# Attention pipeline: two probability buffers instead of three, the transposed-probability copies divided between ScalarE and VectorE by head, and a pipeline one cycle shorter

A Trainium2 kernel in raw Bass, reviewed for correctness before it was run.

## The reference

~~~python
import math
import jax, jax.numpy as jnp
from jax import lax
import numpy as np
D_MODEL = 1024
BATCH = 1
SEQ = 2048
DEPTH = 1
DEC_BATCH = 1
DEC_SEQ = 64
PAST_LEN = 512
CHUNK = 64
N_BAND_PAST = 8
BAND_PAST = N_BAND_PAST * CHUNK
N_HEADS_A = 8
HEAD_DIM = 64
D_ATTN = N_HEADS_A * HEAD_DIM
MAX_REL = 256
N_REL = 2 * MAX_REL + 1
D_RNN = 512
N_RNN_BLOCKS = 8
RNN_BLOCK = D_RNN // N_RNN_BLOCKS
CONV_W = 4
RG_C = 8.0
D_FF = 2816
FFN_CONV_W = 3
EPS = 1e-6
NEG_INF = -1e30
D_IN = 3 * D_ATTN + 2 * D_RNN + 2 * D_MODEL
SPLIT_POINTS = (D_ATTN, 2 * D_ATTN, 3 * D_ATTN, 3 * D_ATTN + D_RNN,
                3 * D_ATTN + 2 * D_RNN, 3 * D_ATTN + 2 * D_RNN + D_MODEL)
kernel_name = "hybrid_chunk_band_rglru_convffn_step"
def rmsnorm(x, g):
    xf = x.astype(jnp.float32)
    y = xf * lax.rsqrt(jnp.mean(xf * xf, axis=-1, keepdims=True) + EPS)
    return (y * g.astype(jnp.float32)).astype(x.dtype)
def adaln(c, w, b):
    m = jax.nn.silu(c) @ w + b
    return jnp.split(m, 3, axis=-1)
def modulate(x, g, shift, scale):
    return rmsnorm(x, g) * (1 + scale[:, None, :]) + shift[:, None, :]
def causal_dwconv(x, prev, w, b):
    width = w.shape[0]
    T = x.shape[1]
    xp = jnp.concatenate([prev, x], axis=1)
    y = b + sum(xp[:, j:j + T] * w[j] for j in range(width))
    return y, xp[:, xp.shape[1] - (width - 1):]
def band_bias(table, n_q, n_past, n_k):
    rel = n_past + jnp.arange(n_q)[:, None] - jnp.arange(n_k)[None, :]
    idx = jnp.clip(rel, -MAX_REL, MAX_REL) + MAX_REL
    return jnp.transpose(table[idx], (2, 0, 1))
def band_attend(q, kb, vb, bias, key_valid):
    s = jnp.einsum('bnthd,bnmhd->bnhtm', q, kb).astype(jnp.float32) * (HEAD_DIM ** -0.5)
    s = s + bias.astype(jnp.float32)[None, None]
    s = jnp.where(key_valid[None, :, None, None, :], s, NEG_INF)
    p = jax.nn.softmax(s, axis=-1).astype(vb.dtype)
    return jnp.einsum('bnhtm,bnmhd->bnthd', p, vb)
def mixer_a_prompt(q, k, v, table):
    B, S, H, dh = q.shape
    nc = S // CHUNK
    nb = N_BAND_PAST + 1
    pad = jnp.zeros((B, BAND_PAST, H, dh), k.dtype)
    kc = jnp.concatenate([pad, k], axis=1).reshape(B, nc + N_BAND_PAST, CHUNK, H, dh)
    vc = jnp.concatenate([pad, v], axis=1).reshape(B, nc + N_BAND_PAST, CHUNK, H, dh)
    idx = jnp.arange(nc)[:, None] + jnp.arange(nb)[None, :]
    kb = kc[:, idx].reshape(B, nc, nb * CHUNK, H, dh)
    vb = vc[:, idx].reshape(B, nc, nb * CHUNK, H, dh)
    valid = jnp.repeat(idx >= N_BAND_PAST, CHUNK, axis=1)
    bias = band_bias(table, CHUNK, BAND_PAST, nb * CHUNK)
    o = band_attend(q.reshape(B, nc, CHUNK, H, dh), kb, vb, bias, valid)
    rows = min(BAND_PAST, S)
    return o.reshape(B, S, H * dh), k[:, S - rows:], v[:, S - rows:]
def mixer_a_sample(q, k, v, past_k, past_v, table):
    B, T, H, dh = q.shape
    P = past_k.shape[1]
    kk = jnp.concatenate([past_k, k], axis=1)[:, None]
    vv = jnp.concatenate([past_v, v], axis=1)[:, None]
    valid = jnp.ones((1, P + T), dtype=bool)
    bias = band_bias(table, T, P, P + T)
    o = band_attend(q[:, None], kk, vv, bias, valid)[:, 0]
    return o.reshape(B, T, H * dh), k, v
def _lin_combine(left, right):
    a1, b1 = left
    a2, b2 = right
    return a1 * a2, a2 * b1 + b2
def rg_lru(x, h0, wa, ba, wx, bx, lam):
    B, T, _ = x.shape
    xb = x.reshape(B, T, N_RNN_BLOCKS, RNN_BLOCK)
    r = jax.nn.sigmoid((jnp.einsum('btni,nij->btnj', xb, wa).reshape(B, T, D_RNN) + ba).astype(jnp.float32))
    ig = jax.nn.sigmoid((jnp.einsum('btni,nij->btnj', xb, wx).reshape(B, T, D_RNN) + bx).astype(jnp.float32))
    log_a = -RG_C * r * jax.nn.softplus(-lam.astype(jnp.float32))
    a = jnp.exp(log_a)
    u = jnp.sqrt(-jnp.expm1(2.0 * log_a)) * (ig * x.astype(jnp.float32))
    u = u.at[:, 0].add(a[:, 0] * h0.astype(jnp.float32))
    _, hs = lax.associative_scan(_lin_combine, (a, u), axis=1)
    return hs.astype(x.dtype), hs[:, -1].astype(x.dtype)
def setup_inputs(seed: int = 0) -> dict:
    key = jax.random.key(seed)
    ks = iter(jax.random.split(key, 40))
    f32 = jnp.float32
    nrm = lambda shape, s: s * jax.random.normal(next(ks), shape, f32)
    a_rows = min(BAND_PAST, PAST_LEN)
    u = jax.random.uniform(next(ks), (DEPTH, D_RNN), f32, 0.9, 0.999)
    a0 = u ** (1.0 / RG_C)
    lam = jnp.log(a0) - jnp.log1p(-a0)
    return {
        "x_prompt": nrm((BATCH, SEQ, D_MODEL), 1.0),
        "x_sample": nrm((DEC_BATCH, DEC_SEQ, D_MODEL), 1.0),
        "c_prompt": nrm((BATCH, D_MODEL), 1.0),
        "c_sample": nrm((DEC_BATCH, D_MODEL), 1.0),
        "cache_k": nrm((DEPTH, DEC_BATCH, a_rows, N_HEADS_A, HEAD_DIM), 1.0),
        "cache_v": nrm((DEPTH, DEC_BATCH, a_rows, N_HEADS_A, HEAD_DIM), 1.0),
        "state_rnn_conv": nrm((DEPTH, DEC_BATCH, CONV_W - 1, D_RNN), 1.0),
        "state_rnn_h": nrm((DEPTH, DEC_BATCH, D_RNN), 0.5),
        "state_ffn_conv": nrm((DEPTH, DEC_BATCH, FFN_CONV_W - 1, 2 * D_FF), 1.0),
        "mod_mix_w": nrm((DEPTH, D_MODEL, 3 * D_MODEL), 0.5 * D_MODEL ** -0.5),
        "mod_mix_b": nrm((DEPTH, 3 * D_MODEL), 0.02),
        "norm_mix_g": 1.0 + nrm((DEPTH, D_MODEL), 0.05),
        "w_in": nrm((DEPTH, D_MODEL, D_IN), D_MODEL ** -0.5),
        "rel_bias_table": nrm((DEPTH, N_REL, N_HEADS_A), 0.2),
        "rnn_conv_w": nrm((DEPTH, CONV_W, D_RNN), CONV_W ** -0.5),
        "rnn_conv_b": nrm((DEPTH, D_RNN), 0.02),
        "rnn_gate_a_w": nrm((DEPTH, N_RNN_BLOCKS, RNN_BLOCK, RNN_BLOCK), RNN_BLOCK ** -0.5),
        "rnn_gate_a_b": nrm((DEPTH, D_RNN), 0.02),
        "rnn_gate_x_w": nrm((DEPTH, N_RNN_BLOCKS, RNN_BLOCK, RNN_BLOCK), RNN_BLOCK ** -0.5),
        "rnn_gate_x_b": nrm((DEPTH, D_RNN), 0.02),
        "rnn_lambda": lam,
        "w_branch": nrm((DEPTH, D_ATTN + D_RNN, D_MODEL), D_RNN ** -0.5),
        "w_out": nrm((DEPTH, D_MODEL, D_MODEL), D_MODEL ** -0.5),
        "mod_ffn_w": nrm((DEPTH, D_MODEL, 3 * D_MODEL), 0.5 * D_MODEL ** -0.5),
        "mod_ffn_b": nrm((DEPTH, 3 * D_MODEL), 0.02),
        "norm_ffn_g": 1.0 + nrm((DEPTH, D_MODEL), 0.05),
        "ffn_up_w": nrm((DEPTH, D_MODEL, 2 * D_FF), D_MODEL ** -0.5),
        "ffn_conv_w": nrm((DEPTH, FFN_CONV_W, 2 * D_FF), FFN_CONV_W ** -0.5),
        "ffn_conv_b": nrm((DEPTH, 2 * D_FF), 0.02),
        "ffn_down_w": nrm((DEPTH, D_FF, D_MODEL), D_FF ** -0.5),
        "final_norm_g": 1.0 + nrm((D_MODEL,), 0.05),
    }
def reference(x_prompt, x_sample, c_prompt, c_sample, cache_k, cache_v, state_rnn_conv,
              state_rnn_h, state_ffn_conv, mod_mix_w, mod_mix_b, norm_mix_g, w_in,
              rel_bias_table, rnn_conv_w, rnn_conv_b, rnn_gate_a_w, rnn_gate_a_b,
              rnn_gate_x_w, rnn_gate_x_b, rnn_lambda, w_branch, w_out, mod_ffn_w, mod_ffn_b,
              norm_ffn_g, ffn_up_w, ffn_conv_w, ffn_conv_b, ffn_down_w, final_norm_g):
    def run(x, c, past_k, past_v, conv_r, h_r, conv_f):
        B, T, _ = x.shape
        ks_, vs_, crs, hs_, cfs = [], [], [], [], []
        for l in range(DEPTH):
            shift, scale, gate = adaln(c, mod_mix_w[l], mod_mix_b[l])
            h = modulate(x, norm_mix_g[l], shift, scale)
            q, k, v, rx, rg, ga, gb = jnp.split(h @ w_in[l], SPLIT_POINTS, axis=-1)
            q = q.reshape(B, T, N_HEADS_A, HEAD_DIM)
            k = k.reshape(B, T, N_HEADS_A, HEAD_DIM)
            v = v.reshape(B, T, N_HEADS_A, HEAD_DIM)
            if past_k is None:
                attn, k_new, v_new = mixer_a_prompt(q, k, v, rel_bias_table[l])
                cr_prev = jnp.zeros((B, CONV_W - 1, D_RNN), x.dtype)
                h_prev = jnp.zeros((B, D_RNN), x.dtype)
                cf_prev = jnp.zeros((B, FFN_CONV_W - 1, 2 * D_FF), x.dtype)
            else:
                attn, k_new, v_new = mixer_a_sample(q, k, v, past_k[l], past_v[l], rel_bias_table[l])
                cr_prev, h_prev, cf_prev = conv_r[l], h_r[l], conv_f[l]
            xc, cr_new = causal_dwconv(rx, cr_prev, rnn_conv_w[l], rnn_conv_b[l])
            hseq, h_new = rg_lru(xc, h_prev, rnn_gate_a_w[l], rnn_gate_a_b[l],
                                 rnn_gate_x_w[l], rnn_gate_x_b[l], rnn_lambda[l])
            rnn = hseq * jax.nn.gelu(rg)
            merged = (jax.nn.sigmoid(ga) * (attn @ w_branch[l, :D_ATTN])
                      + jax.nn.sigmoid(gb) * (rnn @ w_branch[l, D_ATTN:]))
            x = x + gate[:, None, :] * (merged @ w_out[l])
            shift, scale, gate = adaln(c, mod_ffn_w[l], mod_ffn_b[l])
            h = modulate(x, norm_ffn_g[l], shift, scale)
            up, cf_new = causal_dwconv(h @ ffn_up_w[l], cf_prev, ffn_conv_w[l], ffn_conv_b[l])
            val, gt = jnp.split(up, 2, axis=-1)
            x = x + gate[:, None, :] * ((val * jax.nn.gelu(gt)) @ ffn_down_w[l])
            ks_.append(k_new); vs_.append(v_new); crs.append(cr_new); hs_.append(h_new); cfs.append(cf_new)
        y = rmsnorm(x, final_norm_g)
        return y, jnp.stack(ks_), jnp.stack(vs_), jnp.stack(crs), jnp.stack(hs_), jnp.stack(cfs)
    y_prompt, k_p, v_p, rc_p, h_p, fc_p = run(x_prompt, c_prompt, None, None, None, None, None)
    y_sample, k_s, v_s, rc_s, h_s, fc_s = run(x_sample, c_sample, cache_k, cache_v,
                                              state_rnn_conv, state_rnn_h, state_ffn_conv)
    return (y_prompt, y_sample, k_p, v_p, k_s, v_s, rc_p, rc_s, h_p, h_s, fc_p, fc_s)
_drawn_inputs = setup_inputs
def setup_inputs(seed=0):
    import zlib
    import numpy as np
    out = dict(_drawn_inputs(seed))
    spreads = {}
    factors = {'cache_k': 6.174,
     'cache_v': 5.041,
     'rel_bias_table': 8.0,
     'rnn_gate_a_b': 8.0,
     'rnn_gate_x_b': 6.527,
     'ffn_conv_b': 8.0}
    for name, (base, spread) in spreads.items():
        noise = np.random.default_rng([zlib.crc32(name.encode()), seed]).standard_normal(out[name].shape)
        drawn = base * np.exp(spread * noise) if base else spread * noise
        out[name] = __import__('jax').numpy.asarray(drawn.astype(out[name].dtype))
    for name, factor in factors.items():
        out[name] = (out[name] * factor).astype(out[name].dtype)
    return out
~~~

## The kernel before

This version passed the check below.

Parts that the change does not touch are left out, as marked.

~~~python
from contextlib import ExitStack
import concourse.bass as bass
from concourse import mybir
ALU = mybir.AluOpType
ACT = mybir.ActivationFunctionType
F32 = mybir.dt.float32
F16 = mybir.dt.float16
ds = bass.ds
P = 128
D = 1024
KT = D // P
TP, TS = 2048, 64
T = TP + TS
NT = TP // P
HD = 64
NJ = 4
PAST = 512
KEYS = TP + PAST + TS
BAND = 640
DFF = 2816
NF = DFF // P
EPS = 1e-6
WS, XS = 256.0, 8.0
CS = 1.0 / (WS * XS)
MASKED = 1e30
ARENA = 56256
DMA_SCRATCH = 4096
TH, CE, NE, CF = T // 2, 176, 6, 352
WSF, XS2 = 64.0, 2.0
CSF = 1.0 / (WSF * XS2)
WSD, XSD = 128.0, 4.0
CSD = 1.0 / (WSD * XSD)
BLOCKS = [(0, 424), (424, 424), (848, 424), (1272, 424), (1696, 416)]
PASSES = [(0, 0), (0, 1), (1, 0)]
NR = 16
LB, LU = T + 3, T + 6
NS, WC = 6, 353
NX, NP = 6, 9
NI, NG = NF // 2, 3
NB = 3
NQ = NI - NB
HW = CF // 2
COLS = {}
NPAR = 0
# ... lines 45 to 48 left out
def build(nc, a):
    ctx = ExitStack()
    with ctx:
        def sem(name):
            return ctx.enter_context(nc.semaphore(name))
        arena = ctx.enter_context(nc.sbuf_tensor("arena", [P, ARENA], F32))
        ps = ctx.enter_context(nc.psum_tensor("ps", [P, 8, 512], F32))
# ... lines 56 to 65 left out
        epsc, at = carve(at, 1)
        ident, at = carve(at, P)
        mod, at = carve(at, 96)
        modv = mod.rearrange("p (m f s) -> p m f s", m=2, s=2)
# ... lines 70 to 82 left out
        HB = at
# ... lines 84 to 118 left out
        def of_set(o, n, dt=F32):
            return [at_(b + o, n, dt) for b in (0, 33792)]
        qs = [v.rearrange("p (h t) -> p h t", h=2) for v in of_set(0, 2 * T, F16)]
        khh = [v.rearrange("p (h t) -> p h t", h=2) for v in of_set(2112, 2 * KEYS, F16)]
        kll = of_set(4736, KEYS, F16)
        vv = [v.rearrange("p (i d) -> p i d", d=P) for v in of_set(7360, 21 * P)]
        bias = [v.rearrange("p (h n) -> p h n", h=2) for v in of_set(10048, 2 * BAND)]
        craw = at_(16128, PAST)
        mixT = at_(16896, KT * 2 * T, F16).rearrange("p (k s t) -> p k s t", k=KT, s=2)
        pr = [at_(o, 2 * BAND).rearrange("p (h n) -> p h n", h=2) for o in (45120, 13056, 14336)]
        pt = [[at_(o, 2 * BAND).rearrange("p (e n) -> p e n", e=5) for o in lot]
              for lot in ((46400, 51776), (53056, 11328))]
        mark, least = (at_(o, 2) for o in (47808, 47810))
        sm, inv = (at_(o, 4).rearrange("p (b h) -> p b h", b=2) for o in (47812, 47816))
        crow = at_(51816, 2 * 512)
        crowv = crow.rearrange("p (s d) -> p s d", s=2)
        dmw = [at_(52840 + 512 * i, 512) for i in range(2)]
        djunk = at_(53864, 512)
        dpart = at_(54888, 2 * 64).rearrange("p (n w) -> p n w", w=2)
# ... lines 138 to 157 left out
        LF = T + 2
# ... lines 159 to 183 left out
        bias_d = nc.dram_tensor("bias_rows", (8, 768), F32, kind="Internal").ap()
        band_d = nc.dram_tensor("band", (P, 8, BAND), F32, kind="Internal").ap()
        q_d = nc.dram_tensor("queries", (NJ, P, 2, T), F16, kind="Internal").ap()
        k_d = nc.dram_tensor("keys", (NJ, P, 2, T), F16, kind="Internal").ap()
        v_d = nc.dram_tensor("values", (NT + 1, P, 512), F32, kind="Internal").ap()
        th_d = nc.dram_tensor("gates", (KT, P, 2, T), F32, kind="Internal").ap()
        rnn_d = nc.dram_tensor("recurrent_outputs", (NJ, P, 2, T), F16, kind="Internal").ap()
        merged_d = nc.dram_tensor("merged", (P, KT, 2, 2, TH), F16, kind="Internal").ap()
        x1_d = nc.dram_tensor("x_after_mixers", (KT, P, 2, TH), F32, kind="Internal").ap()
        hid_d = nc.dram_tensor("ffn_hidden", (P, 2 * NG, NF, 2, HW), F32, kind="Internal").ap()
        hdc_d = nc.dram_tensor("hidden_combinations", (P, NG, NQ, 2, 7, 2, HW), F16, kind="Internal").ap()
        wdc_d = nc.dram_tensor("down_combinations", (P, 4 * NI, 7, 2, P), F16, kind="Internal").ap()
# ... lines 196 to 265 left out
        r_ready = sem("r_ready")
        t_filled = sem("t_filled")
        t_act = sem("t_act")
        t_dve = sem("t_dve")
        o_filled = sem("o_filled")
        p_scaled = sem("p_scaled")
        ot_hi = sem("ot_hi")
# ... lines 273 to 351 left out
        RECUR, GATES, HEADS = 0, 1, 2
# ... lines 353 to 363 left out
        def chunk(s):
            return WC * s, min(WC, LB - WC * s)
        V_TILES = tuple((p, p + 8) for p in range(NP - 1)) + ((NT,),)
        V_ORDER = [i for lot in V_TILES for i in lot]
# ... lines 368 to 371 left out
        NUNIT = 2 * (NT + 1)
        FULL = 2 * (NT - 4) + 2
        class Unit:
            def __init__(self, u):
                self.u, self.j, self.i = u, u // NUNIT, u % NUNIT
                self.h, self.p, self.b = u % 2, u % NUNIT // 2, u // NUNIT % 2
                self.sample = self.p == NT
                self.rows = TS if self.sample else P
                self.q0 = P * self.p
                self.w = PAST + TS if self.sample else min(BAND, P * (self.p + 1))
                self.k0 = TP if self.sample else max(0, self.p - 4) * P
                self.v0 = NT if self.sample else max(0, self.p - 4)
                self.b0 = 0 if self.sample else BAND - self.w
                self.tile = u // 2
                self.chunks = (self.w + P - 1) // P
        NU = NUNIT * NJ
        NTILE = NU // 2
        class Group:
            def __init__(self, n):
                self.n, self.j, self.m = n, n // LOTS, n % LOTS
                t0 = (NT + 1) * self.j + 2 * self.m
                self.tiles = [Unit(2 * t) for t in ((t0,) if self.m == LOTS - 1 else (t0, t0 + 1))]
                self.first, self.last = self.tiles[0], self.tiles[-1]
                self.rows = sum(x.rows for x in self.tiles)
                self.end = self.last.tile + (4 if self.m < LOTS - 2 else 3)
            def slots(self, x):
                return x.v0 - self.first.v0
            def blocks(self):
                has = [range(self.slots(x), self.slots(x) + x.chunks) for x in self.tiles]
                every = sorted(set(e for r in has for e in r))
                both = [(e, 0, len(has)) for e in every if all(e in r for r in has)]
                one = [(e, i, i + 1) for e in every for i, r in enumerate(has)
                       if e in r and not all(e in q for q in has)]
                return both, one
            def part(self, cycle):
                both, one = self.blocks()
                if self.m >= LOTS - 2 or len(both) == 1:
                    return both + one if cycle == self.end else []
                k = (len(both) + 1) // 2
                return both[0:k] + one[0:1] if cycle < self.end else both[k:] + one[1:]
        LOTS = NT // 2 + 1
        NLOT = LOTS * NJ
        def group_of(t):
            j, i = t // (NT + 1), t % (NT + 1)
            return Group(LOTS * j + i // 2)
        def parts_in(cycle):
            return [Group(n) for n in range(NLOT) if Group(n).end - 1 <= cycle <= Group(n).end and Group(n).part(cycle)]
        def ended_in(cycle):
            return [Group(n) for n in range(NLOT) if Group(n).end == cycle]
        out_cols = ps[:, 7, 0:2 * P]
        def wide(n):
            return sum(Unit(k).w > 512 for k in range(n))
        A_ORDER, B_ORDER = (0, 7, 1, 5), (3, 4, 2, 6)
        N_SEQ = [("A", 0)] + [t for p in range(1, NP) for t in (("A", p), ("B", p - 1))] + [("B", NP - 1)]
        N_COUNT = {(p, c): 4 * i + k + 1 for i, (lot, p) in enumerate(N_SEQ)
                   for k, c in enumerate(A_ORDER if lot == "A" else B_ORDER)}
        def width0(p):
            return P if p < NP - 1 else TS // 2
        NTOK = NT + 1
        def token_tiles(p):
            return range(2 * p, min(2 * p + 2, NTOK))
        HALF_RING = 2 + 32
        NRING = 2 * HALF_RING
        RING_AT = {1: (0, 1, 0, 1, 0, 0, 1, 0), 2: (0, 0, 0, 1, 0, 0, 2, 0), 3: (2, 2, 1, 1, 2, 0, 2, 0),
# ... lines 436 to 439 left out
        CROW_ROUND = 8
        def ring_before(r):
            return sum(sum(v) for k, v in RING_AT.items() if k < r)
        OUT_SPLITS = ((), (), (), ((2, 0),), (), ((3, 1), (4, 2)), ((2, 3), (3, 4), (4, 5)), ((2, 6), (3, 7)))
        Y_PARTS = ((0, 5), (5, 8))
        ND = 4 * NG
# ... lines 446 to 462 left out
        FACTORS = ((1, 1), (2, 3), (5, 5), (4, 4), (0, 0), (6, 2), (3, 6))
        def q_count(n, x, k):
            return 7 * sum(len(chunks_of(m)) for m in range(n)) + 7 * x + k + 1
        def q_done(n, c):
            return q_count(n, len(chunks_of(n)) - 1, products_of(n).index(c))
# ... lines 468 to 471 left out
        EV_STEPS = ("c11", "y11", "u2", "w", "c12", "y12", "u3", "c22", "y22", "c21", "y21")
        EV_LAST = ("u2", "w", "c12", "y12", "u3", "c22", "y22", "c11", "y11", "c21", "y21")
# ... lines 474 to 486 left out
        NITEM = 2 * NG * NQ
        LOOPS = NQ
# ... lines 489 to 496 left out
        LOAD_BASE = 8 * (NITEM + 2)
        SUM_BASE, HI_BASE, LO_BASE = 4 * NITEM, 2 * NITEM, 2 * NITEM + 6
        def loads_done(s):
            return LOAD_BASE + 16 * sum(k % 2 == s % 2 and k != NB - 1 for k in range(s + 1))
        LAST = NF - 1
        E_LAST = (0, 1, 5, 3, 2, 4, 6)
        def value_stores(n):
            return sum(1 + (V_ORDER[k] >= NT - 4) for k in range(n % 2, n + 1, 2))
        VST = [value_stores(NT), value_stores(NT - 1)]
        @block.sync
        def _(sp):
# ... lines 508 to 623 left out
            def ring_loads(r, n0, n1):
                for k in range(ring_before(r) + 2 + n0, min(ring_before(r) + 2 + n1, NRING)):
                    ring_load(k)
            for r in range(NR):
# ... lines 628 to 658 left out
                if r == 3:
                    sp.wait_ge(bias_rows_stored, 16)
                    sp.dma_start(band_d.rearrange("q h n -> h q n"),
                                 bass.AP(bias_d.tensor, P - 1, [[768, 8], [-1, P], [1, BAND]])).then_inc(band_stored, 16)
            KEY_PIECES = ((0, TP, 0), (TP, T, TP + PAST))
            def queries_and_keys(j):
# ... lines 665 to 674 left out
            def values_and_bias(j):
                b = j % 2
                s = values_loaded[b]
                sp.dma_start(bias[b], band_d[:, 2 * j:2 * j + 2, :]).then_inc(bias_loaded, 16)
                sp.dma_start(vv[b][:, 0:NT, :], v_d[0:NT, :, P * j:P * j + P].rearrange("i p d -> p i d")).then_inc(s, 16)
                sp.dma_start(vv[b][0:TS, NT + 4, :], v_d[NT, 0:TS, P * j:P * j + P]).then_inc(s, 16)
# ... lines 681 to 714 left out
            for j in range(NJ):
                if j == NJ - 1:
                    for k in range(NJ):
                        sp.dma_start(mixT[:, NJ + k], rnn_d[k]).then_inc(mix_loaded, 16)
                    sp.wait_ge(o_filled, LOTS * (NJ - 1))
                    merge_tile(0)
                    merge_tile(1)
                if j + 1 < NJ:
                    if j >= 1:
                        sp.wait_ge(o_filled, LOTS * j)
                    queries_and_keys(j + 1)
                    values_and_bias(j + 1)
# ... lines 727 to 736 left out
            def x_tile(e):
                p, h = e // 2, e % 2
                sp.dma_start(xb[h], a["x_cols"][:, :, h, CE * p:CE * p + CE].rearrange("k p t -> p k t"))\
                    .then_inc(res_loaded[h], 16)
            sp.wait_ge(o_filled, NLOT)
            merge_gates(1)
            sp.wait_ge(ot_ready, NLOT)
# ... lines 744 to 972 left out
        def _(pool):
            pool.memset(ident, 0.0).then_inc(ident_ready, 1)
            pool.wait_ge(ident_ready, 1)
            pool.affine_select(out=ident, in_=ident, compare_op=ALU.not_equal, fill=1.0, base=0,
                               pattern=[[-1, P]], channel_multiplier=1).then_inc(ident_ready, 1)
            pool.memset(ones, 1.0).then_inc(ident_ready, 1)
# ... lines 979 to 991 left out
            def cached_halves(j):
# ... lines 993 to 995 left out
                if j >= 2:
                    pool.wait_ge(o_filled, LOTS * (j - 1))
                own = [slice(64 * h, 64 * h + 64) for h in range(2)]
                for h in range(2):
                    pool.tensor_copy(khh[b][own[h], h, cols], craw[own[h]]).then_inc(kc_hi, 1)
                    yield
                for h in range(2):
                    pool.wait_ge(kc_hi, 6 * j + 2)
                    pool.tensor_copy(khh[b][own[1 - h], h, cols], khh[b][own[h], h, cols]).then_inc(kc_hi, 1)
                    yield
                    pool.tensor_tensor(kll[b][own[h], cols], craw[own[h]], khh[b][own[h], h, cols], ALU.subtract)\
                        .then_inc(kc_hi, 1)
                    yield
            def scaled(x):
                own = pr[x.tile % 3][0:x.rows, x.h, 0:x.w]
                pool.wait_ge(r_ready, x.u + 1)
                pool.tensor_tensor(own, own, inv[0:x.rows, x.tile % 2, x.h:x.h + 1].to_broadcast([x.rows, x.w]),
                                   ALU.mult).then_inc(p_scaled, 1)
            halves = [cached_halves(j) for j in range(NJ)]
            for c in range(NTILE):
                j, i = c // (NT + 1), c % (NT + 1)
                for h in range(2):
                    keep_above_zero(pool, kc_hi, 6 * j + min(6, max(0, i - 4)))
                    scaled(Unit(2 * c + h))
                if 4 <= i < 10:
                    pool.wait_ge(p_scaled, 2 * c + 2)
# ... lines 1022 to 1080 left out
        def _(act):
# ... lines 1082 to 1084 left out
            act.wait_ge(sp_a, 2)
            act.activation(small[:, 4:8], small[:, 0:4], ACT.Exp, scale=-1.0).then_inc(sp_a, 1)
            def roots0(p):
                t0, t1 = token_tiles(p)[0], token_tiles(p)[-1] + 1
                rows = P if t0 < NT else TS
                act.wait_ge(n_sq, t1)
                act.activation(nstd[0:rows, t0:t1], nsum[0:rows, t0:t1], ACT.Sqrt, scale=1.0 / D, bias=epsc[0:rows])\
                    .then_inc(n_std, 1)
            def modulate0(e):
# ... lines 1094 to 1097 left out
                for k in range(KT if src else 4):
                    ins = act.activation(x[:, k, 0:w], x[:, k, 0:w], ACT.Identity,
                                         scale=coefv[:, 0, 0, src, k:k + 1], bias=coefv[:, 0, 1, src, k:k + 1])
                ins.then_inc(n_mod, 1)
            def squares0(t):
# ... lines 1103 to 1245 left out
            def pads(j):
                keep_above_zero(act, q_stored, 32 * j)
                act.activation(rowA[:, 0:3], ident[:, 0:3], ACT.Copy, scale=0.0)
                if j == 0:
                    for row in (rowUv, rowUg):
                        act.activation(row[:, TP + 3:TP + 6], ident[:, 0:3], ACT.Copy, scale=0.0)
                act.activation(rowA[:, TP + 3:TP + 6], col("cstate", 3 * j, 3), ACT.Copy).then_inc(x_pad, 1)
            def tap(j, s):
# ... lines 1254 to 1257 left out
                act.activation(bufX[s % 2][:, 0:w], rowA[:, t0:t0 + w], ACT.Identity, scale=col("cw", 4 * j),
                               bias=col("cb", j)).then_inc(x_tap, 1)
            def gate_weights_hi(j):
                act.wait_ge(gw_loaded, 16 * j + 32)
# ... lines 1262 to 1267 left out
            def gates(j, s):
# ... lines 1269 to 1271 left out
                cols = rowA[:, t0:t0 + w]
                act.activation(cols, ps[:, 4, 0:w], ACT.Tanh, scale=0.5 * CS, bias=half_bias(0, j)).then_inc(x_act, 1)
                act.wait_ge(x_gate, 2 * n + 2)
                keep_above_zero(act, x_d2, 3 * (n - 1))
                act.activation(bufI[s % 2][:, 0:w], ps[:, 5, 0:w], ACT.Tanh, scale=0.5 * CS, bias=half_bias(1, j)).then_inc(x_act, 1)
                act.wait_ge(x_act, 4 * n + 1)
                keep_above_zero(act, x_d2, 3 * n - 2)
                act.activation(bufT[:, 0:w], cols, ACT.Tanh, scale=half_bias(2, j), bias=half_bias(2, j)).then_inc(x_act, 1)
                act.activation(cols, cols, ACT.Exp, scale=half_bias(3, j), bias=half_bias(3, j)).then_inc(x_act, 1)
            def root(j, s):
                n, (t0, w) = NS * j + s, chunk(s)
# ... lines 1283 to 1382 left out
                if i == 2:
                    q_hi(j)
            for q in range(3):
                c21(NR - 1, q)
            gate_rows_g(NR - 1)
            def exps(x):
                b = x.tile % 2
                act.wait_ge(s_added, x.u + 1)
                keep_above_zero(act, r_ready, x.u - 3)
                own = pr[x.tile % 3][0:x.rows, x.h, 0:x.w]
                act.activation(own, own, ACT.Exp, scale=-1.0,
                               bias=least[0:x.rows, x.h:x.h + 1],
                               accum_out=sm[0:x.rows, b, x.h:x.h + 1]).then_inc(p_ready, 1)
            def probs(x):
                G = group_of(x.tile)
                act.wait_ge(t_filled, x.u + 1)
                keep_above_zero(act, o_filled, G.n - 1)
                m, e, c0 = min(4, x.chunks), G.slots(x), x.q0 - G.first.q0
                src = ps[:, 4 + 2 * x.h, 0:m * P].rearrange("p (e n) -> p e n", e=m)
                act.activation(pt[G.n % 2][x.h][:, e:e + m, c0:c0 + x.rows], src[:, :, 0:x.rows], ACT.Copy).then_inc(t_act, 1)
            def out_hi(G):
                act.wait_ge(o_filled, G.n + 1)
                act.activation(mixT[:, G.j, 0, G.first.q0:G.first.q0 + G.rows], out_cols[:, 0:G.rows], ACT.Copy, scale=XS)\
                    .then_inc(ot_hi, 1)
            def merge_hi(f):
# ... lines 1408 to 1433 left out
                        last_tile_part(1, 1024)
                    if n == 3:
                        act.wait_ge(d_mlo, 5 * f + 3)
                        act.dma_start(out[:, :, 0, 0:1024], mstage[:, :, 0:1024]).then_inc(m_stored[0], 16)
                act.wait_ge(d_mlo, 5 * f + 5)
                act.dma_start(out[:, :, 1, 0:1024], mstage[:, :, 1024:TP]).then_inc(m_stored[1], 16)
                for h in range(2):
                    act.dma_start(out[:, :, h, 1024:TH], mstage[:, :, TP + 32 * h:TP + 32 * h + 32])\
                        .then_inc(m_stored[1], 16)
            for c in range(NTILE + 4):
                for G in ended_in(c - 1):
                    out_hi(G)
                for h in range(2):
                    if 2 <= c < NTILE + 2:
                        probs(Unit(2 * c - 4 + h))
                    if c < NTILE:
                        exps(Unit(2 * c + h))
                if c == 3:
                    act.wait_ge(th_stored[0], 32 * KT)
                    act.wait_ge(rnn_stored, 112 * NJ)
                if c == NTILE - 6:
                    merge_hi(0)
            for f in range(KT):
                merge(f)
            def square(e, m):
                act.wait_ge(e_x1, 8 * e + m + 1)
# ... lines 1460 to 1462 left out
            def root(e):
                act.wait_ge(norm_ss, e + 1)
                act.activation(estd, ps[:, 4 + e % 2, 0:CE], ACT.Sqrt, scale=1.0 / D, bias=epsc).then_inc(norm_std, 1)
            def modulate2(e, n):
                h = hbuf[e % 2]
                if n == 0:
                    act.wait_ge(e_h, e + 1)
                for k in (2 * n, 2 * n + 1):
                    for src, t0, t1 in ((0, 0, CE if e < 2 * NE - 2 else CE - 32), (1, CE - 32, CE)):
                        if src == 0 or e >= 2 * NE - 2:
                            ins = act.activation(h[:, k, t0:t1], h[:, k, t0:t1], ACT.Identity,
                                                 scale=coefv[:, 1, 0, src, k:k + 1], bias=coefv[:, 1, 1, src, k:k + 1])
                if n == 1 or n == 3:
                    ins.then_inc(e_mod, 1)
# ... lines 1477 to 1539 left out
            def first_tap(f, s):
# ... lines 1541 to 1550 left out
                else:
                    act.wait_ge(f_ev, 6 * f + 12)
                    if not tile_is(f, 0):
                        act.wait_ge(h_stored, 96 * f)
                act.activation(out, u[:, 0:LF], ACT.Identity, scale=w0, bias=fb).then_inc(f_tap, 1)
            HF = LF // 2
            def gelu(f, i):
# ... lines 1558 to 1597 left out
            act.wait_ge(e_h, 2 * NE)
            act.activation(uval[:, 0:2], ident[:, 0:2], ACT.Copy, scale=0.0)
            copy(0, 1, 0)
            modulate2(2 * NE - 1, 0)
# ... lines 1602 to 1615 left out
            act.wait_ge(e_lo, 7 * NE)
            act.activation(ugate[:, 0:2], ident[:, 0:2], ACT.Copy, scale=0.0)
            pads(0)
            copy(0, 0, 2)
# ... lines 1620 to 1712 left out
            def root2(g, h):
                act.wait_ge(norm_ss, 2 * NE + 2 * g + h + 1)
                act.activation(gacc[h], ps[:, norm_bank(g, h), 0:CF], ACT.Sqrt, scale=1.0 / D, bias=epsc).then_inc(norm_std, 1)
            for n in range(ND):
                g, s = n // 4, NB * (n // 4 + 1)
# ... lines 1718 to 1731 left out
        def _(dve):
# ... lines 1733 to 2001 left out
            def rnn_product(j, s):
# ... lines 2003 to 2007 left out
                pieces = ((0, w),) if s < NS - 1 else ((0, TP - t0), (TP + 3 - t0, w))
                for c0, c1 in pieces:
                    ins = dve.tensor_tensor(bufR[:, c0:c1], x[:, c0:c1], rowG[:, t0 + c0:t0 + c1], ALU.mult)
                ins.then_inc(x_prod, 1)
            def rnn_lo(j, s):
# ... lines 2013 to 2030 left out
            RING_ORDER = (0, 7, 1, 2, 3, 4, 5, 6)
            def ring(r, place):
                lot = RING_AT.get(r, (0,) * 8)
                k0 = ring_before(r) + sum(lot[p] for p in RING_ORDER[0:RING_ORDER.index(place)])
                for k in range(k0, k0 + lot[place]):
                    ring_step(k)
# ... lines 2037 to 2123 left out
                    q_lo(j)
            def mask(j):
                b = j % 2
                dve.wait_ge(bias_loaded, 16 * j + 16)
                dve.memset(bias[b][0:64, :, BAND - 64:BAND], MASKED)
                chain(dve.memset(bias[b][64:128, :, 0:64], MASKED))
            def scores(x):
                h, rows, w = x.h, x.rows, x.w
                dve.wait_ge(s_filled, x.u + 1)
                keep_above_zero(dve, t_filled, x.u - 5)
                if w > 512:
                    src = ps[0:rows, 2 * h:2 * h + 2, :].rearrange("p b n -> p (b n)")[:, 0:w]
                else:
                    src = ps[0:rows, 2 * h, 0:w]
                dve.memset(mark[:, h:h + 1], 0.0)
                dve.tensor_tensor_reduce(pr[x.tile % 3][0:rows, h, 0:w], src, bias[x.b][0:rows, h, x.b0:x.b0 + w], 1.0, 3.0e38,
                                         ALU.add, ALU.min, least[0:rows, h:h + 1]).then_inc(s_added, 1)
            def probs(x):
                if x.w > 512:
                    G, k = group_of(x.tile), min(P, x.w - 512)
                    e, c0 = (G.slots(x) + 4) % 5, x.q0 - G.first.q0
                    dve.wait_ge(t_filled, x.u + 1)
                    keep_above_zero(dve, o_filled, G.n - 1)
                    dve.tensor_copy(pt[G.n % 2][x.h][0:k, e, c0:c0 + x.rows], ps[0:k, 5, P * x.h:P * x.h + x.rows]).then_inc(t_dve, 1)
            def inverse_sums(x):
                own = slice(x.h, x.h + 1)
                dve.wait_ge(p_ready, x.u + 1)
                keep_above_zero(dve, p_scaled, x.u - 3)
                dve.reciprocal(inv[0:x.rows, x.tile % 2, own], sm[0:x.rows, x.tile % 2, own]).then_inc(r_ready, 1)
            def out_lo(G):
                t = slice(G.first.q0, G.first.q0 + G.rows)
                dve.wait_ge(ot_hi, G.n + 1)
                dve.scalar_tensor_tensor(mixT[:, G.j, 1, t], out_cols[:, 0:G.rows], XS, mixT[:, G.j, 0, t],
# ... lines 2157 to 2199 left out
                chain(dve.tensor_scalar(modraw, modraw, 0.5, None, ALU.mult))
                chain(rows_of(modraw[:, 0:16], 0, 16, 8))
                chain(rows_of(modraw[:, 16:64], 1, 0, 24))
                coefficients(1, 0, KT)
                for m in range(2):
                    for s in range(2):
                        ins = dve.tensor_scalar(gcolv[:, m, s], modv[:, m, 16:24, s], (CS, CSD)[m], None, ALU.mult)
                chain(ins)
            mask(0)
            for c in range(NTILE + 4):
                if c < NTILE:
                    scores(Unit(2 * c))
                if 0 < c <= NTILE:
                    inverse_sums(Unit(2 * c - 1))
                for G in ended_in(c - 1):
                    out_lo(G)
                if c < NTILE:
                    scores(Unit(2 * c + 1))
                if 2 <= c < NTILE + 2:
                    probs(Unit(2 * c - 4))
                    probs(Unit(2 * c - 3))
                if c < NTILE:
                    inverse_sums(Unit(2 * c))
                if c % (NT + 1) == 10 and c // (NT + 1) + 1 < NJ:
                    mask(c // (NT + 1) + 1)
                if c == NTILE - 5:
                    merge_lo(0)
            for f in range(KT):
                merge(f)
            merged_lo(5 * KT - 1)
            def x_new(e, m):
                h = e % 2
# ... lines 2232 to 2274 left out
            E_ORDER = (0, 1, 5, 3, 4, 2, 6)
# ... lines 2276 to 2495 left out
            def add_square(n, k):
# ... lines 2497 to 2499 left out
                if u:
                    dve.wait_ge(g_acc, u)
                if first:
                    if n >= 4:
                        dve.wait_ge(norm_rs, 2 * NE + 2 * (n // 4 - 1) + h + 1)
# ... lines 2505 to 2560 left out
        def _(pe):
            pe.wait_ge(ident_ready, 4)
            def modulation(g):
# ... lines 2564 to 2568 left out
                for k in range(KT):
                    if g == 0 and k == 2:
                        pe.wait_ge(mw_loaded[0], 16)
                    own = slice(32 * (k % 4), 32 * (k % 4) + 32)
                    mm = pe.matmul(ps[own, 4 + g, :], csw[:, k, :], mw[:, 4 * g:4 * g + 4, k, :],
                                   start=(k < 4), stop=(k >= 4), skip_group_check=True)
                mm.then_inc(mod_filled, 1)
# ... lines 2576 to 2616 left out
            for p in range(NP):
# ... lines 2618 to 2634 left out
                for t in token_tiles(2):
                    norm_rows(t)
            def passes(out, wt, act_t, k0, k1, K, first, last, sem_, partial=False):
                for k in range(k0, k1):
                    for n, (wp, hp) in enumerate(PASSES):
                        mm = pe.matmul(out, wt[:, k, wp, :], act_t[:, k, hp],
                                       start=(first and k == 0 and n == 0), stop=(last and k == K - 1 and n == 2),
                                       skip_group_check=partial)
                if sem_ is not None:
# ... lines 2644 to 2679 left out
            GATE_SLOTS = {(0, 3): 0, (0, 5): 1, (1, 2): 2, (1, 4): 3, (1, 6): 4, (2, 2): 5}
# ... lines 2681 to 2687 left out
            pe.wait_ge(p_ev, 6 * NR)
            def scores(*units):
                x = units[0]
                if x.i == 0:
                    pe.wait_ge(at_loaded[x.b], 160 * (x.j // 2) + 160)
                if x.sample:
                    pe.wait_ge(kc_hi, 6 * x.j + 6)
                pieces = [(bank, c, x.k0 + 512 * bank) for bank, c in ((0, min(x.w, 512)), (1, x.w - 512)) if c > 0]
                q = slice(x.q0, x.q0 + x.rows)
                for y in units:
                    keep_above_zero(pe, s_added, y.u - 1)
# ... lines 2699 to 2701 left out
                for bank, c, k in pieces:
                    for y in units:
                        hi = slice(64 * y.h, 64 * y.h + 64)
                        mm = pe.matmul(ps[0:x.rows, 2 * y.h + bank, 0:c], qs[x.b][hi, y.h, q], kll[x.b][hi, k:k + c],
                                       start=False, stop=True)
                        if bank == pieces[-1][0]:
                            mm.then_inc(s_filled, 1)
            def probs(x):
                pe.wait_ge(p_scaled, x.u + 1)
                keep_above_zero(pe, t_act, x.u - 1)
                for c in range(x.chunks):
                    k = min(P, x.w - c * P)
                    if c == 4:
                        keep_above_zero(pe, t_dve, wide(x.u))
                    bank, c0 = (4 + 2 * x.h, P * c) if c < 4 else (5, P * x.h)
                    mm = pe.transpose(ps[0:k, bank, c0:c0 + x.rows],
                                      pr[x.tile % 3][0:x.rows, x.h, c * P:c * P + k], ident[0:x.rows, 0:x.rows])
                mm.then_inc(t_filled, 1)
            def outs(G, cycle):
                x = G.last
                if G.m == 0:
                    pe.wait_ge(values_loaded[x.b], x.b + 1 + 48 * (x.j // 2) + 48)
                pe.wait_ge(t_act, x.u + 2)
                keep_above_zero(pe, t_dve, wide(x.u + 2))
                keep_above_zero(pe, ot_ready, G.n)
                both, one = G.blocks()
                for e, i0, i1 in G.part(cycle):
                    ch = G.first.v0 + e
                    k = min(P, x.w - e * P) if x.sample else P
                    c0, c1 = P * i0, P * i0 + (G.rows if i1 - i0 == len(G.tiles) else P)
                    for h in range(2):
                        mm = pe.matmul(out_cols[64 * h:64 * h + 64, c0:c1], vv[x.b][0:k, ch, 64 * h:64 * h + 64],
                                       pt[G.n % 2][h][0:k, e % 5, c0:c1], start=(e == both[0][0]),
                                       stop=(cycle == G.end and (e, i0, i1) == G.part(cycle)[-1]), skip_group_check=True)
                if cycle == G.end:
                    mm.then_inc(o_filled, 1)
            def product(out, w, k0, k1, wt, t):
                for k in range(k0, k1):
                    for m, (wp, hp) in enumerate(PASSES):
                        mm = pe.matmul(out, wt[:, wp, k, :], mixT[:, k, hp, t:t + w],
                                       start=(k == k0 and m == 0), stop=(k == k1 - 1 and m == 2))
                mm.then_inc(d_filled, 1)
            def merge_product(g, m):
                f, (t, w) = g // 5, BLOCKS[g % 5]
                keep_above_zero(pe, d_dve, 2 * g - 6)
                product(ps[:, 2 * (g % 4) + m, 0:w], w, 4 * m, 4 * m + 4, dsp[f % 2], t)
            for c in range(NTILE + 3):
                if c < NTILE:
                    scores(Unit(2 * c), Unit(2 * c + 1))
                if 2 <= c < NTILE + 2:
                    probs(Unit(2 * c - 4))
                    probs(Unit(2 * c - 3))
                for G in parts_in(c):
                    outs(G, c)
            pe.wait_ge(mix_loaded, 16 * NJ)
            pe.wait_ge(d_split, 1)
            pe.wait_ge(s_added, NU)
            merge_product(0, 1)
            pe.wait_ge(ot_ready, NLOT)
            for g in range(5 * KT):
                if g % 5 == 0:
                    pe.wait_ge(d_split, g // 5 + 1)
                for m in (1, 0):
                    if g or m == 0:
# ... lines 2766 to 2821 left out
            def sum_squares2(g, h):
# ... lines 2823 to 2827 left out
                if g < NG - 1 and h:
                    pe.wait_ge(norm_std, 2 * NE + 2 * g + 1)
                last = g == NG - 1 and h == 1
                mm = pe.matmul(ps[:, norm_bank(g, h), 0:CF], ones, gacc[h], start=True, stop=not last)
                if last:
                    pe.wait_ge(norm_sq, 16 * NE + 4 * ND)
                    mm = pe.matmul(ps[:, norm_bank(g, h), 0:CF], ones, gsq[(4 * ND - 1) % 2], start=False, stop=True)
# ... lines 2835 to 2854 left out
            def down_product(n, x, k):
                g, chunks, c = n // 4, chunks_of(n), products_of(n)[k]
                (i0, i1), (wi, bi) = chunks[x], FACTORS[c]
                if x == 0:
                    bank_wait(n, k)
# ... lines 2860 to 2881 left out
_IN = [("params", (P, NPAR)), ("rel_table", (8, 513)), ("w_mod", (16, P, KT, P)), ("w_mod_rest", (32, P, D)), ("c", (2, D)),
# ... lines 2883 to 2885 left out
_OUT = [("k_prompt", (NJ, P, PAST)), ("k_sample", (NJ, P, TS)), ("v_prompt", (4, P, NJ, P)),
        ("v_sample", (TS, NJ, P)), ("rnn_hold", (P, 32)), ("y", (KT, P, 2, TH)),
        ("ffn_hold", (P, 176))]
def declare(nc):
    a = {}
    for name, shape in _IN:
        a[name] = nc.dram_tensor(f"in_{name}", shape, F32, kind="ExternalInput").ap()
    for name, shape in _OUT:
        a[name] = nc.dram_tensor(f"out_{name}", shape, F32, kind="ExternalOutput").ap()
# ... lines 2895 to 2963 left out
~~~

## The change

The change shortens the attention pipeline by one tile, so a tile's probabilities are transposed one cycle after its scores and `pr` needs two buffers instead of three. Evacuating the transposes is split by head: ScalarE copies head 0 from bank 4 and VectorE copies head 1 from bank 6, with VectorE still taking the fifth chunk of wide tiles from bank 5. `dve_copies` replaces `wide` so that TensorE can wait on the new VectorE counts. Group ends and loop bounds move to match.

~~~diff
--- before.py
+++ after.py
@@ -124,9 +124,9 @@
         vv = [v.rearrange("p (i d) -> p i d", d=P) for v in of_set(7360, 21 * P)]
         bias = [v.rearrange("p (h n) -> p h n", h=2) for v in of_set(10048, 2 * BAND)]
         craw = at_(16128, PAST)
         mixT = at_(16896, KT * 2 * T, F16).rearrange("p (k s t) -> p k s t", k=KT, s=2)
-        pr = [at_(o, 2 * BAND).rearrange("p (h n) -> p h n", h=2) for o in (45120, 13056, 14336)]
+        pr = [at_(o, 2 * BAND).rearrange("p (h n) -> p h n", h=2) for o in (45120, 13056)]
         pt = [[at_(o, 2 * BAND).rearrange("p (e n) -> p e n", e=5) for o in lot]
               for lot in ((46400, 51776), (53056, 11328))]
         mark, least = (at_(o, 2) for o in (47808, 47810))
         sm, inv = (at_(o, 4).rearrange("p (b h) -> p b h", b=2) for o in (47812, 47816))
@@ -392,9 +392,9 @@
                 t0 = (NT + 1) * self.j + 2 * self.m
                 self.tiles = [Unit(2 * t) for t in ((t0,) if self.m == LOTS - 1 else (t0, t0 + 1))]
                 self.first, self.last = self.tiles[0], self.tiles[-1]
                 self.rows = sum(x.rows for x in self.tiles)
-                self.end = self.last.tile + (4 if self.m < LOTS - 2 else 3)
+                self.end = self.last.tile + (3 if self.m < LOTS - 2 else 2)
             def slots(self, x):
                 return x.v0 - self.first.v0
             def blocks(self):
                 has = [range(self.slots(x), self.slots(x) + x.chunks) for x in self.tiles]
@@ -418,10 +418,10 @@
             return [Group(n) for n in range(NLOT) if Group(n).end - 1 <= cycle <= Group(n).end and Group(n).part(cycle)]
         def ended_in(cycle):
             return [Group(n) for n in range(NLOT) if Group(n).end == cycle]
         out_cols = ps[:, 7, 0:2 * P]
-        def wide(n):
-            return sum(Unit(k).w > 512 for k in range(n))
+        def dve_copies(n):
+            return sum((Unit(k).w > 512) + Unit(k).h for k in range(n))
         A_ORDER, B_ORDER = (0, 7, 1, 5), (3, 4, 2, 6)
         N_SEQ = [("A", 0)] + [t for p in range(1, NP) for t in (("A", p), ("B", p - 1))] + [("B", NP - 1)]
         N_COUNT = {(p, c): 4 * i + k + 1 for i, (lot, p) in enumerate(N_SEQ)
                    for k, c in enumerate(A_ORDER if lot == "A" else B_ORDER)}
@@ -1006,9 +1006,9 @@
                     pool.tensor_tensor(kll[b][own[h], cols], craw[own[h]], khh[b][own[h], h, cols], ALU.subtract)\
                         .then_inc(kc_hi, 1)
                     yield
             def scaled(x):
-                own = pr[x.tile % 3][0:x.rows, x.h, 0:x.w]
+                own = pr[x.tile % 2][0:x.rows, x.h, 0:x.w]
                 pool.wait_ge(r_ready, x.u + 1)
                 pool.tensor_tensor(own, own, inv[0:x.rows, x.tile % 2, x.h:x.h + 1].to_broadcast([x.rows, x.w]),
                                    ALU.mult).then_inc(p_scaled, 1)
             halves = [cached_halves(j) for j in range(NJ)]
@@ -1388,10 +1388,9 @@
             def exps(x):
                 b = x.tile % 2
                 act.wait_ge(s_added, x.u + 1)
                 keep_above_zero(act, r_ready, x.u - 3)
-                own = pr[x.tile % 3][0:x.rows, x.h, 0:x.w]
-                act.activation(own, own, ACT.Exp, scale=-1.0,
+                act.activation(pr[b][0:x.rows, x.h, 0:x.w], pr[b][0:x.rows, x.h, 0:x.w], ACT.Exp, scale=-1.0,
                                bias=least[0:x.rows, x.h:x.h + 1],
                                accum_out=sm[0:x.rows, b, x.h:x.h + 1]).then_inc(p_ready, 1)
             def probs(x):
                 G = group_of(x.tile)
@@ -1439,16 +1438,17 @@
                 act.dma_start(out[:, :, 1, 0:1024], mstage[:, :, 1024:TP]).then_inc(m_stored[1], 16)
                 for h in range(2):
                     act.dma_start(out[:, :, h, 1024:TH], mstage[:, :, TP + 32 * h:TP + 32 * h + 32])\
                         .then_inc(m_stored[1], 16)
-            for c in range(NTILE + 4):
-                for G in ended_in(c - 1):
+            for c in range(NTILE + 2):
+                if c < NTILE:
+                    exps(Unit(2 * c))
+                for G in ended_in(c):
                     out_hi(G)
-                for h in range(2):
-                    if 2 <= c < NTILE + 2:
-                        probs(Unit(2 * c - 4 + h))
-                    if c < NTILE:
-                        exps(Unit(2 * c + h))
+                if c < NTILE:
+                    exps(Unit(2 * c + 1))
+                if 0 < c <= NTILE:
+                    probs(Unit(2 * c - 2))
                 if c == 3:
                     act.wait_ge(th_stored[0], 32 * KT)
                     act.wait_ge(rnn_stored, 112 * NJ)
                 if c == NTILE - 6:
@@ -2129,23 +2129,30 @@
                 chain(dve.memset(bias[b][64:128, :, 0:64], MASKED))
             def scores(x):
                 h, rows, w = x.h, x.rows, x.w
                 dve.wait_ge(s_filled, x.u + 1)
-                keep_above_zero(dve, t_filled, x.u - 5)
+                keep_above_zero(dve, t_filled, x.u - 3)
                 if w > 512:
                     src = ps[0:rows, 2 * h:2 * h + 2, :].rearrange("p b n -> p (b n)")[:, 0:w]
                 else:
                     src = ps[0:rows, 2 * h, 0:w]
                 dve.memset(mark[:, h:h + 1], 0.0)
-                dve.tensor_tensor_reduce(pr[x.tile % 3][0:rows, h, 0:w], src, bias[x.b][0:rows, h, x.b0:x.b0 + w], 1.0, 3.0e38,
+                dve.tensor_tensor_reduce(pr[x.tile % 2][0:rows, h, 0:w], src, bias[x.b][0:rows, h, x.b0:x.b0 + w], 1.0, 3.0e38,
                                          ALU.add, ALU.min, least[0:rows, h:h + 1]).then_inc(s_added, 1)
             def probs(x):
+                if x.h == 0 and x.w <= 512:
+                    return
+                G = group_of(x.tile)
+                m, e, c0 = min(4, x.chunks), G.slots(x), x.q0 - G.first.q0
+                dve.wait_ge(t_filled, x.u + 1)
+                keep_above_zero(dve, o_filled, G.n - 1)
+                if x.h:
+                    src = ps[:, 6, 0:m * P].rearrange("p (e n) -> p e n", e=m)
+                    dve.tensor_copy(pt[G.n % 2][1][:, e:e + m, c0:c0 + x.rows], src[:, :, 0:x.rows]).then_inc(t_dve, 1)
                 if x.w > 512:
-                    G, k = group_of(x.tile), min(P, x.w - 512)
-                    e, c0 = (G.slots(x) + 4) % 5, x.q0 - G.first.q0
-                    dve.wait_ge(t_filled, x.u + 1)
-                    keep_above_zero(dve, o_filled, G.n - 1)
-                    dve.tensor_copy(pt[G.n % 2][x.h][0:k, e, c0:c0 + x.rows], ps[0:k, 5, P * x.h:P * x.h + x.rows]).then_inc(t_dve, 1)
+                    k, e = min(P, x.w - 512), (e + 4) % 5
+                    dve.tensor_copy(pt[G.n % 2][x.h][0:k, e, c0:c0 + x.rows], ps[0:k, 5, P * x.h:P * x.h + x.rows])\
+                        .then_inc(t_dve, 1)
             def inverse_sums(x):
                 own = slice(x.h, x.h + 1)
                 dve.wait_ge(p_ready, x.u + 1)
                 keep_above_zero(dve, p_scaled, x.u - 3)
@@ -2205,22 +2212,21 @@
                     for s in range(2):
                         ins = dve.tensor_scalar(gcolv[:, m, s], modv[:, m, 16:24, s], (CS, CSD)[m], None, ALU.mult)
                 chain(ins)
             mask(0)
-            for c in range(NTILE + 4):
+            for c in range(NTILE + 2):
                 if c < NTILE:
                     scores(Unit(2 * c))
+                    scores(Unit(2 * c + 1))
+                    inverse_sums(Unit(2 * c))
                 if 0 < c <= NTILE:
-                    inverse_sums(Unit(2 * c - 1))
-                for G in ended_in(c - 1):
+                    probs(Unit(2 * c - 2))
+                for G in ended_in(c):
                     out_lo(G)
                 if c < NTILE:
-                    scores(Unit(2 * c + 1))
-                if 2 <= c < NTILE + 2:
-                    probs(Unit(2 * c - 4))
-                    probs(Unit(2 * c - 3))
-                if c < NTILE:
-                    inverse_sums(Unit(2 * c))
+                    inverse_sums(Unit(2 * c + 1))
+                if 0 < c <= NTILE:
+                    probs(Unit(2 * c - 1))
                 if c % (NT + 1) == 10 and c // (NT + 1) + 1 < NJ:
                     mask(c // (NT + 1) + 1)
                 if c == NTILE - 5:
                     merge_lo(0)
@@ -2707,23 +2713,26 @@
                         if bank == pieces[-1][0]:
                             mm.then_inc(s_filled, 1)
             def probs(x):
                 pe.wait_ge(p_scaled, x.u + 1)
-                keep_above_zero(pe, t_act, x.u - 1)
+                if x.h:
+                    keep_above_zero(pe, t_dve, dve_copies(x.u - 1) if x.u > 1 else 0)
+                else:
+                    keep_above_zero(pe, t_act, x.tile)
                 for c in range(x.chunks):
                     k = min(P, x.w - c * P)
                     if c == 4:
-                        keep_above_zero(pe, t_dve, wide(x.u))
+                        keep_above_zero(pe, t_dve, dve_copies(x.u - x.h))
                     bank, c0 = (4 + 2 * x.h, P * c) if c < 4 else (5, P * x.h)
                     mm = pe.transpose(ps[0:k, bank, c0:c0 + x.rows],
-                                      pr[x.tile % 3][0:x.rows, x.h, c * P:c * P + k], ident[0:x.rows, 0:x.rows])
+                                      pr[x.tile % 2][0:x.rows, x.h, c * P:c * P + k], ident[0:x.rows, 0:x.rows])
                 mm.then_inc(t_filled, 1)
             def outs(G, cycle):
                 x = G.last
                 if G.m == 0:
                     pe.wait_ge(values_loaded[x.b], x.b + 1 + 48 * (x.j // 2) + 48)
-                pe.wait_ge(t_act, x.u + 2)
-                keep_above_zero(pe, t_dve, wide(x.u + 2))
+                pe.wait_ge(t_act, x.tile + 1)
+                pe.wait_ge(t_dve, dve_copies(x.u + 2))
                 keep_above_zero(pe, ot_ready, G.n)
                 both, one = G.blocks()
                 for e, i0, i1 in G.part(cycle):
                     ch = G.first.v0 + e
@@ -2744,16 +2753,16 @@
             def merge_product(g, m):
                 f, (t, w) = g // 5, BLOCKS[g % 5]
                 keep_above_zero(pe, d_dve, 2 * g - 6)
                 product(ps[:, 2 * (g % 4) + m, 0:w], w, 4 * m, 4 * m + 4, dsp[f % 2], t)
-            for c in range(NTILE + 3):
+            for c in range(NTILE + 2):
                 if c < NTILE:
                     scores(Unit(2 * c), Unit(2 * c + 1))
-                if 2 <= c < NTILE + 2:
-                    probs(Unit(2 * c - 4))
-                    probs(Unit(2 * c - 3))
                 for G in parts_in(c):
                     outs(G, c)
+                if 0 < c <= NTILE:
+                    probs(Unit(2 * c - 2))
+                    probs(Unit(2 * c - 1))
             pe.wait_ge(mix_loaded, 16 * NJ)
             pe.wait_ge(d_split, 1)
             pe.wait_ge(s_added, NU)
             merge_product(0, 1)
~~~

## The check

The check is the build for the chip, then a run in the instruction-level simulator with its race detector on. The run must end, and the outputs must be finite and agree with the reference within bounds. The ways it can end:

A. it passes
B. a data race: two accesses to the same memory (SBUF, PSUM or DRAM) that nothing orders, a PSUM bank conflict among them
C. a semaphore race: a wait that different increments can meet, or an increment or clear that is not ordered with a wait and can change what the wait sees
D. deadlock or hang: instructions wait on each other for ever, whether the build finds the cycle, the simulator stops, or the run times out
E. NaN or inf turns up in an output or on the way
F. wrong values: finite, but they differ from the reference by more than the check allows
G. a read of memory that was never written or still holds another tile's data, or an access out of bounds
H. the build refuses the kernel: no space, an operand or instruction that the hardware rules do not allow, or a check of the builder such as low-precision accumulation
I. the chip stops the program with an error

## The review, before the run

**Group ends and trips.** `end` is `last.tile + 3`, or `+ 2` for the last two lots. Within one j the lots end at cycles 4, 6, …, 16, then 17 and 18, and the next j's lot 0 ends at 21. No two lots share a bank 7 window. The last lot ends at 67 + 2 = 69, which `range(NTILE + 2)` reaches on all three engines. Safe.

**`pr`, two buffers.** VectorE overwrites `pr[x.tile % 2]` after `keep_above_zero(dve, t_filled, x.u - 3)`, so unit u-4 has been transposed. That is the previous user of the same slot and head. Safe.

**`least`, `sm`, `inv`.**
- `scores(2c)` follows `inverse_sums(2c-1)`, so both exps that read `least` are done.
- `sm` is guarded by `r_ready >= u-3`, and `inv` by `p_scaled >= u-3`.

**`pt`.**
- Both writers wait `o_filled >= G.n-1`. Lot n-2 ends no later than the cycle before the first copy of lot n: for tiles 2m and 2m+1 it ends at 2m and the copy runs in 2m+1.
- `outs` waits `t_act >= x.tile + 1` (one ScalarE copy per tile) and `t_dve >= dve_copies(x.u + 2)`. Both counts match the increments.
- The slot arithmetic `(e + 4) % 5` is unchanged.

**Deadlock.** In cycle c, `outs` needs copies from cycle c-1 at the latest. The transposes need `inverse_sums` from cycle c-1. `out_hi` and `out_lo` need only TensorE's `outs`, which precede its transposes. No cycle found.

**Banks 4 and 6.** Head 0 waits `t_act >= x.tile`. Head 1 waits `t_dve >= dve_copies(x.u - 1)`, which covers the previous tile's bank 6 copy. Safe.

**Bank 7.** `outs` waits `ot_ready >= G.n`, and `out_lo` follows `ot_hi`. Serialized.

**mixT.** The first `out_hi` now runs in ScalarE cycle 4, still after the `c == 3` waits on `th_stored` and `rnn_stored`. `pt[1]` is now first written in cycle 3, before that wait. The hidden layout decides whether this matters, so it is a lesser doubt.

**Bank 5 deserves the least trust.** Both heads put their fifth chunk there: head 0 in columns 0:128 and head 1 in 128:256. The only guard is `keep_above_zero(pe, t_dve, dve_copies(x.u - x.h))`.

Take tile 4, the first wide tile, with units 8 and 9. `dve_copies(8)` is 4, one head-1 copy for each of tiles 0 to 3. Unit 8 waits for 4, and unit 9 waits for `dve_copies(9 - 1)`, again 4. Unit 9's wait merely repeats the one at its head.

VectorE's copy of unit 8's fifth chunk, `ps[0:k, 5, P * x.h:...]`, is the fifth increment. VectorE may start it once `t_filled` reaches 9. TensorE goes straight on to unit 9 and transposes its chunk 4 into bank 5. Nothing orders that write against the VectorE read.

`p_scaled` does not help. `inverse_sums(9)` runs in VectorE cycle 4, and `probs(Unit(8))` runs in cycle 5.

The old guard, `wide(x.u)`, was 1 for unit 9 and did wait for unit 8's copy. The gap recurs on every wide tile: 12 prompt tiles and the sample tile for each j.

The bytes are disjoint, but the bank and the partition quadrants are the same. The Trainium skill's page "PSUM — Partial Sum Buffer" says a TensorE write and a VectorE read in one bank and quadrant collide even at different columns, and that ordering must be by bank. A detector that checks banks by ordering reports this. One that compares only bytes, or only actual time overlap, may not, because VectorE often reaches the copy late.

**Numerics and layout.** The head-1 copy keeps shape, dtype and indices, and only the engine changes. No unwritten PSUM is read: the first four chunks of every tile are full, and `0:k` bounds the fifth.

Chances: A 0.29, B 0.60, C 0.02, D 0.03, E 0.01, F 0.02, G 0.01, H 0.01, I 0.01

Forecast: B

## The result

The version failed with a data race.

~~~text
PsumBankConflict: PSUM bank conflict (core 0): DVE READ(ps) and the earlier PE WRITE(ps) both use PSUM bank 5, partitions 0-31, and nothing orders them: the earlier instruction is PE instruction #4721 and engine DVE is only synchronized with PE instructions through #4716. Two engines may not access one 2048-byte PSUM bank within the same 32-partition quadrant at the same time, reads included and whether or not their bytes overlap (here partitions 0-127 on PE and 0-127 on DVE): the bank is one single-ported RAM per partition and the hardware does not arbitrate. On trn2 the NEFF runs to completion and NRT reports TRAINIUM_NC_ERROR_TYPE_PSUM_COLLISION (NRT_EXEC_COMPLETED_WITH_ERR, code 1004), a colliding read can return corrupted data and a colliding Activation or DVE write is mostly dropped; measured for every pairing of a PE write, an Activation read or write and a DVE read or write in one block, clean across quadrants and across banks. Order the two with a semaphore wait, or put them on different banks. (neuron-cc's scheduler fences such pairs, in a pass concourse does not run; Tile serializes the accesses to each PSUM bank.)
Prior Instruction I-18722 :  PE Matmult wait:S[t_dve]>=4 out=[dt.float32@ps_set+2688:[[4096, 128], [1, 128]]] in=[dt.float32@arena_set+561:[[56256, 128], [1, 128]], dt.float32@arena_set+47506:[[56256, 128], [1, 128]]] start_tensor_calc=True stop_tensor_calc=True is_transpose=True tile_size=(128, 128) tile_position=(0, 0)  update:S[t_filled]++1
Current Instruction I-9463 : DVE TensorCopy wait:S[o_filled]>=1 out=[dt.float32@arena_set+48658:[[56256, 128], [1, 128]]] in=[dt.float32@ps_set+2560:[[4096, 128], [1, 128]]]  update:S[t_dve]++1
~~~

## The repair

A later version passed the same check. Against the failing version:

~~~diff
--- before.py
+++ after.py
@@ -2715,19 +2715,19 @@
             def probs(x):
                 pe.wait_ge(p_scaled, x.u + 1)
                 if x.h:
                     keep_above_zero(pe, t_dve, dve_copies(x.u - 1) if x.u > 1 else 0)
                 else:
                     keep_above_zero(pe, t_act, x.tile)
                 for c in range(x.chunks):
                     k = min(P, x.w - c * P)
                     if c == 4:
-                        keep_above_zero(pe, t_dve, dve_copies(x.u - x.h))
+                        keep_above_zero(pe, t_dve, dve_copies(x.u))
                     bank, c0 = (4 + 2 * x.h, P * c) if c < 4 else (5, P * x.h)
                     mm = pe.transpose(ps[0:k, bank, c0:c0 + x.rows],
                                       pr[x.tile % 2][0:x.rows, x.h, c * P:c * P + k], ident[0:x.rows, 0:x.rows])
                 mm.then_inc(t_filled, 1)
             def outs(G, cycle):
                 x = G.last
                 if G.m == 0:
                     pe.wait_ge(values_loaded[x.b], x.b + 1 + 48 * (x.j // 2) + 48)
                 pe.wait_ge(t_act, x.tile + 1)
~~~

## Why

**The fault** is the guard in TensorE's `probs` before the fifth chunk of a wide tile: `keep_above_zero(pe, t_dve, dve_copies(x.u - x.h))`. Both heads put that chunk in bank 5, as `(5, P * x.h)` shows: head 0 in columns 0 to 127, head 1 from column 128. For head 1, `x.u - x.h` stops the count just before head 0 of the same tile, so the wait leaves out the one VectorE read of bank 5 that may still be pending.

**Counting.** `Unit.w` first exceeds 512 at tile 4, which holds units 8 and 9. Before it VectorE makes one copy per tile, for head 1, so `dve_copies(8)` is 4. Unit 9's guard is `dve_copies(9 - 1)`, which is 4. The fifth increment of `t_dve` is the copy of unit 8's fifth chunk, and nothing makes unit 9 wait for it.

**Matching the message.**
- The TensorE write carries `wait:S[t_dve]>=4` and goes to `ps_set+2688`, which is 5 × 512 + 128: bank 5, head 1.
- The VectorE read is at `ps_set+2560`, which is 5 × 512: bank 5, head 0. Its `S[o_filled]>=1` is `G.n - 1` for lot 2, which contains tile 4.
- VectorE's latest tie to TensorE here is `dve.wait_ge(t_filled, x.u + 1)`, that is 9, met by unit 8's last transpose. A wide unit has five transposes, and the report puts the conflicting write (#4721) five TensorE instructions past the last one VectorE is synchronized with (#4716). This fits the last transpose of unit 9.

In the run the write came first and the read followed, with no edge either way. The same arithmetic leaves the gap on every wide tile: p = 4 to 15 and the sample tile, for each j. The report names only one pair.

The version before was safe at this place. Its `t_dve` counted only wide copies, and `wide(9)` is 1, which includes unit 8's.

**The repair** changes one argument: `dve_copies(x.u)`. For unit 9 this is 5, so the transpose into bank 5 waits until VectorE has copied unit 8's fifth chunk. Unit 9's own copies wait for its transposes, and unit 10's guard, `dve_copies(10)` = 7, waits for both of unit 9's copies. Accesses to bank 5 now alternate in a fixed order. For head 0 the argument is unchanged, because `x.h` is 0.

This cures the fault, since the missing edge is added. It also closes no cycle: VectorE's copy of unit 8, and what stands before it in VectorE's queue, need nothing that TensorE issues after unit 8's transposes. The later version passed the whole check.

Everything else in the change is kept: two `pr` buffers, the shorter ends, the copies split by head, and the wait at the top of `probs` for bank 6. None of it needed repair to pass. The evidence does not settle whether the two accesses would overlap in time on a chip.

## On a chip

It can do harm on a chip: by the Trainium skill's page "PSUM — Partial Sum Buffer", a TensorE write and a VectorE read that overlap in one bank and quadrant raise `PSUM_COLLISION`, end with status 1004 and mostly return wrong data to the reader, even at disjoint columns. The code leaves the two unordered; whether they would overlap in time was not run on a chip.

## The review in hindsight

The review was right and named the line. The deciding step was to put numbers into the guard: "Unit 8 waits for 4, and unit 9 waits for `dve_copies(9 - 1)`, again 4." It then ruled out the other possible edge by noting that `inverse_sums(9)` comes a VectorE cycle earlier than `probs(Unit(8))`, and it compared the old `wide(x.u)`, which did cover unit 8. The tile, wait value, bank and columns it gave agree with the tool's report.

One weakness is the hedge that a detector of bytes or of actual time overlap might stay silent "because VectorE often reaches the copy late". No line was worked out for that timing, and the check judges by ordering, so the hedge only lowered the weight on B. The side doubt about `pt[1]` being written before the `c == 3` waits is answered by the repaired version, which keeps that order and passed.

## What to carry to other kernels

When PSUM copies move between engines or a semaphore gains new increments, recount each guard with real unit numbers, and ask whether it includes the last access by the other engine to that bank, not merely to those bytes. Two heads with disjoint columns in the same bank and partition quadrants still need an order between one head's read and the other head's write. An offset in a wait count that suffices for a bank owned by one head can be one copy short for a bank that both share.
